# A change to a kernel

A Trainium2 kernel in raw Bass. Each change is traced through the code before it is run; then its result is given, and at the end why.

## The inputs

From the reference program:

~~~python
D_MODEL = 1024
BATCH = 1
SEQ = 512
DEPTH = 2
DEC_BATCH = 8
DEC_SEQ = 1
PAST_LEN = 512
PAGE_SIZE = 128
DEPTH_A = DEPTH // 2
DEPTH_B = DEPTH - DEPTH_A
A_HEAD = 64
A_HEADS = D_MODEL // A_HEAD
LORA_DECAY = 64
LORA_AAA = 64
LORA_MV = 32
LORA_GATE = 160
LNX_EPS = 64e-5
WINDOWS = (128, 512, 2048)
DILATIONS = (1, 4, 16)
N_GROUPS_B = len(WINDOWS)
B_HEAD = 64
B_HEADS_PER_GROUP = D_MODEL // B_HEAD
B_KV_HEADS = 4
B_REP = B_HEADS_PER_GROUP // B_KV_HEADS
QBLOCK = 128
N_BUCKETS = 32
MAX_DISTANCE = 2048
MOE_GROUPS = 4
MOE_EXPERTS_PER_GROUP = 4
MOE_EXPERTS = MOE_GROUPS * MOE_EXPERTS_PER_GROUP
MOE_TOP_K = 2
MOE_HIDDEN = 512
ALPHA = (2.0 * DEPTH) ** 0.25
BETA = (8.0 * DEPTH) ** -0.25
LN_EPS = 1e-5
kernel_name = 'yoco_rwkv7_dilated_hmoe_step'
~~~

The reference program's inputs, by name, type and shape:

~~~text
x_prompt: float32 [1, 512, 1024]
x_sample: float32 [8, 1, 1024]
state_a_wkv: float32 [1, 8, 16, 64, 64]
state_a_shift: float32 [1, 8, 1024]
cache_kv_g0: float32 [8, 128, 2, 4, 64]
cache_kv_g1: float32 [8, 512, 2, 4, 64]
cache_kv_g2: float32 [8, 512, 2, 4, 64]
ln_g: float32 [2, 2, 1024]
ln_b: float32 [2, 2, 1024]
a_mu: float32 [1, 6, 1024]
a_w_rkv: float32 [1, 3, 1024, 1024]
a_w0: float32 [1, 1024]
a_w1: float32 [1, 1024, 64]
a_w2: float32 [1, 64, 1024]
a_a0: float32 [1, 1024]
a_a1: float32 [1, 1024, 64]
a_a2: float32 [1, 64, 1024]
a_v0: float32 [0, 1024]
a_v1: float32 [0, 1024, 32]
a_v2: float32 [0, 32, 1024]
a_g1: float32 [1, 1024, 160]
a_g2: float32 [1, 160, 1024]
a_k_k: float32 [1, 1024]
a_k_a: float32 [1, 1024]
a_r_k: float32 [1, 16, 64]
a_lnx_g: float32 [1, 1024]
a_lnx_b: float32 [1, 1024]
a_w_o: float32 [1, 1024, 1024]
b_w_kv: float32 [1024, 3, 2, 4, 64]
b_w_q: float32 [1, 1024, 3072]
b_w_o: float32 [1, 1024, 1024]
rel_bias: float32 [32, 48]
moe_w_gc: float32 [2, 1024, 4]
moe_b_gc: float32 [2, 4]
moe_w_gf: float32 [2, 1024, 4, 4]
moe_b_gf: float32 [2, 4, 4]
moe_w_gate: float32 [2, 16, 1024, 512]
moe_w_up: float32 [2, 16, 1024, 512]
moe_w_down: float32 [2, 16, 512, 1024]
~~~

## The kernel

This version passes the check below. Parts that the changes do not touch are left out, as marked.

~~~python
import math
from contextlib import ExitStack
import numpy as np
import concourse.bass as bass
from concourse import mybir
F32 = mybir.dt.float32
I32 = mybir.dt.int32
U32 = mybir.dt.uint32
ACT = mybir.ActivationFunctionType
ALU = mybir.AluOpType
AX = mybir.AxisListType.X
D = 1024
SEQ = 512
REQ = 8
ROWS = SEQ + REQ
TILES = 5
KT = D // 128
HALF = ROWS // 2
HEADS = 16
HD = 64
PAIRS = HEADS // 2
CHUNK = 64
CHUNKS = SEQ // CHUNK
EXPERTS = 16
GROUPS = 4
HIDDEN = 512
ALPHA = 4.0 ** 0.25
LN_EPS = 1e-5
LNX_EPS = 64e-5
KVH = 4
REP = 4
NEG = -1.0e30
DECAY = -math.exp(-0.5)
RING = 6
# ... lines 35 to 42 left out
def tile_rows(t):
    return 128 if t < 4 else REQ
RKV_END = 12
TIME_OUT_END = RKV_END + 4
MOE0_END = TIME_OUT_END + 6 * EXPERTS
KV_END = MOE0_END + 6
ATT_OUT_END = KV_END + 16
MOE1_END = ATT_OUT_END + 6 * EXPERTS
# ... lines 51 to 57 left out
        self.at, self.parts, self.n = {}, [], 0
    def add(self, name, a):
        full = np.zeros((128, a.shape[1]), np.float32)
        full[:a.shape[0]] = a
        self.at[name] = (self.n, a.shape[1])
        self.parts.append(full)
        self.n += a.shape[1]
# ... lines 65 to 81 left out
    own = [(0, True)] * 3
# ... lines 83 to 119 left out
class Core:
    def __init__(self, nc, stack, io):
        self.nc, self.io, self.stack = nc, io, stack
        self.names = 0
        self.layout = constants()
        self.banks = [stack.enter_context(nc.psum_tensor(f"bank{i}", [128, 512], F32)) for i in range(8)]
# ... lines 126 to 130 left out
        self.slot_free = nc.alloc_semaphore("weight_slot_free")
# ... lines 132 to 142 left out
        self.used = 0
    def sem(self, name):
        self.names += 1
        self.phase.append(self.nc.alloc_semaphore(f"{name}_{self.names}"))
        return self.phase[-1]
# ... lines 148 to 151 left out
    def sb(self, stack, name, shape, dt=F32):
        self.names += 1
        return stack.enter_context(self.nc.sbuf_tensor(f"{name}_{self.names}", shape, dt))
# ... lines 155 to 157 left out
    def c(self, name, rows=128):
        at, n = self.layout.at[name]
        return self.const[0:rows, at:at + n]
    def att(self, table, name, rows=128):
        layout, tile = table
        at, n = layout.at[name]
# ... lines 164 to 177 left out
    def take_chunk(self, pe):
        i = self.used
        pe.wait_ge(self.landed[self.slot_of[i]], self.lands_at[i])
        self.used += 1
        return self.slots[self.slot_of[i]]
def columns(w, at, n=256):
    return w.rearrange("(k p) n -> p k n", p=128)[:, :, at:at + n]
def as_k(n):
    return lambda slot: slot[:, 0:8 * n].rearrange("p (k n) -> p k n", k=8)
class Feed:
    def __init__(self, core, chunks):
        self.core, self.chunks = core, chunks
    def upto(self, sp, used_here, stop, pool=range(RING)):
        core = self.core
        while core.issued < stop and core.held_by[core.oldest(pool)] < core.used_at_block + used_here:
            view, src = self.chunks[core.issued]
            core.load_chunk(sp, view, src, pool)
def to_feature_major(core, rows, feats, feed=None, wait=None):
    nc, ps = core.nc, core.banks
    turned, copied = core.sem("turned"), core.sem("turn_copied")
    core.used_at_block = core.used
    with nc.Block() as block:
        @block.sync
        def _(sp):
            if feed:
                feed.upto(sp, 0, RKV_END)
        @block.tensor
        def _(pe):
            for b in range(2 * TILES):
                tile, half = divmod(b, 2)
                n = tile_rows(tile)
                if b >= 8:
                    pe.wait_ge(copied, b - 7)
                for q in range(4):
                    kt = 4 * half + q
                    ins = pe.transpose(ps[b % 8][:, q * 128:q * 128 + n], rows[0:n, tile, kt * 128:(kt + 1) * 128],
                                       core.c("ident")[0:n, 0:n])
                ins.then_inc(turned, 1)
        @block.vector
        def _(dve):
            for b in range(2 * TILES):
                tile, half = divmod(b, 2)
                n = tile_rows(tile)
                dve.wait_ge(turned, b + 1)
                src = ps[b % 8][:, :].rearrange("p (q t) -> p q t", q=4)[:, :, 0:n]
                dve.tensor_copy(feats[:, 4 * half:4 * half + 4, tile * 128:tile * 128 + n], src).then_inc(copied, 1)
def time_mix_projections(core, vecs, out, kk, feed, low_dram):
    nc, ps, io = core.nc, core.banks, core.io
    with ExitStack() as own:
# ... lines 227 to 233 left out
        order = ("r", "w", "a", "g", "k", "v")
# ... lines 235 to 237 left out
        second, low = room[:, 1040:1040 + D], room[:, 2064:2064 + ROWS]
        g1 = room[:, 2584:2584 + 1280].rearrange("p (k n) -> p k n", k=KT)
        low_ga, low_gb = room[:, 0:ROWS], room[0:32, ROWS:2 * ROWS]
        half = lambda h: slice(h * HALF, (h + 1) * HALF)
        pair = lambda job, h: ps[2 * (job % 4) + h]
        upper, lower = slice(0, 64), slice(64, 128)
        S = core.sem
        ident_in, x_in, shift_in, vectors_in = S("ident_landed"), [S(f"x_landed{t}") for t in range(TILES)], S("shift_landed"), S("vectors_landed")
        const_in, small_in = S("const_landed"), S("lowrank_weights_landed")
        turned, kept_lo, kept_hi, vec_turned, vec_kept, sh_turned = (
            S("x_turned"), S("x_copied_low"), S("x_copied_high"), S("vectors_turned"), S("vectors_copied"), S("shift_turned"))
        edge, delta_made, mixed, mix_used = S("delta_edge"), S("delta_made"), S("mix_ready"), S("mix_used")
        mm, ev = S("product_ready"), S("product_evacuated")
# ... lines 251 to 255 left out
        core.used_at_block = core.used
        with nc.Block() as block:
# ... lines 258 to 286 left out
            def _(pool):
                for l in range(2):
                    pool.dma_start(core.router[:, l, :, 0:4], io["moe_w_gc"][l].rearrange("(k p) g -> p k g", p=128)).then_inc(core.router_landed, 16)
                    pool.dma_start(core.router[:, l, :, 4:20], io["moe_w_gf"][l].rearrange("(k p) g e -> p k (g e)", p=128)).then_inc(core.router_landed, 16)
                    pool.dma_start(core.router_bias[:, l, 0:4], io["moe_b_gc"][l:l + 1].to_broadcast([128, 4])).then_inc(core.router_landed, 16)
                    pool.dma_start(core.router_bias[:, l, 4:20], io["moe_b_gf"][l:l + 1].rearrange("o g e -> o (g e)").to_broadcast([128, 16])).then_inc(core.router_landed, 16)
# ... lines 293 to 406 left out
                def turn(t):
                    n = tile_rows(t)
                    dve.wait_ge(turned, t + 1)
                    src = ps[2 * (t % 4)][:, :].rearrange("p (q t) -> p q t", q=4)[:, :, 0:n]
                    dve.tensor_copy(x[:, 0:4, t * 128:t * 128 + n], src).then_inc(kept_lo, 1)
# ... lines 412 to 470 left out
            def _(act):
                act.dma_start(vrows[0:48, :], io["a_mu"][0].rearrange("c (k p) -> (c k) p", p=128)).then_inc(vectors_in, 16)
                at = 48
                for name in ("a_w0", "a_a0", "a_k_k", "a_k_a", "a_r_k", "a_lnx_g", "a_lnx_b"):
                    src = io[name][0]
                    src = src.rearrange("(k a) b -> k (a b)", a=2) if name == "a_r_k" else src.rearrange("(k p) -> k p", p=128)
                    act.dma_start(vrows[at:at + 8, :], src).then_inc(vectors_in, 16)
                    at += 8
                for t in range(TILES):
                    n = tile_rows(t)
                    act.wait_ge(turned, t + 1)
                    src = ps[2 * (t % 4) + 1][:, :].rearrange("p (q t) -> p q t", q=4)[:, :, 0:n]
# ... lines 483 to 526 left out
def time_mix_chunks(core, f, kk):
    nc, ps, io = core.nc, core.banks, core.io
    QUADS = PAIRS // 2
    with ExitStack() as own:
# ... lines 531 to 551 left out
        PIECE = HD // 8
        st = [core.sb(own, f"state{i}", [128, PIECE, HD])[:, :, :] for i in range(2)]
# ... lines 554 to 566 left out
        S = core.sem
# ... lines 568 to 579 left out
        rows = (slice(0, 64), slice(64, 128))
        ident = core.c("ident")
        over = lambda name, shape: core.c(name).rearrange("p (o t) -> p o t", o=1).to_broadcast([128] + shape)
        over2 = lambda name: core.c(name).rearrange("p (o u t) -> p o u t", o=1, u=1).to_broadcast([128, QUADS, 2, CHUNK])
        at = lambda c: slice(c * CHUNK, (c + 1) * CHUNK)
# ... lines 585 to 592 left out
        with nc.Block() as block:
# ... lines 594 to 789 left out
                def add(k, l):
                    dve.wait_ge(d_ready, 5 * k + l)
                    for hp in range(2):
                        t = blocks(Tt[k % 2][:, :, hp], l, 1)
                        dve.tensor_tensor(t, t, packed(piece(hp, 256, 32), l), ALU.subtract).then_inc(tt_new, 1)
# ... lines 795 to 880 left out
            def _(act):
# ... lines 882 to 888 left out
                def copy_t(k, l):
                    act.wait_ge(t_turned, 5 * k + l)
                    src = ps[2][:, :].rearrange("p (q t) -> p q t", q=PAIRS)
# ... lines 892 to 923 left out
                def copy_vector(n):
                    act.wait_ge(vec_turned, n + 1)
                    for h in range(2):
                        act.activation(halves[2 * n + h][0:REQ], ps[5 + h][0:REQ, :], ACT.Exp if names[n][0] == "w" else ACT.Copy,
                                       scale=DECAY if names[n][0] == "w" else 1.0).then_inc(vec_copied, 1)
# ... lines 929 to 998 left out
        copied, stored = core.sem("state_copied"), core.sem("state_stored")
        back, turned = core.sem("step_y_landed"), core.sem("step_y_turned")
        with nc.Block() as block:
            @block.tensor
            def _(pe):
                for p in range(PAIRS):
                    ins = pe.transpose(ps[p // 4][0:64, (p % 4) * 128:(p % 4) * 128 + 128], M[:, p], core.c("ident"))
                ins.then_inc(done, 1)
                pe.wait_ge(back, 16)
                for kt in range(KT):
                    ins = pe.transpose(ps[2][:, kt * 8:kt * 8 + 8], yrows[:, kt * 128:(kt + 1) * 128], ident[0:REQ, 0:REQ])
                ins.then_inc(turned, 1)
            @block.vector
            def _(dve):
                dve.wait_ge(done, 1)
                for b in range(2):
                    ins = dve.tensor_copy(Sout[:, 4 * b:4 * b + 4], ps[b][0:64, :].rearrange("p (q s) -> p q s", q=4))
                    ins.then_inc(copied, 1)
                dve.wait_ge(turned, 1)
                dve.tensor_copy(f["w"][:, :, SEQ:ROWS], ps[2][:, 0:64].rearrange("p (k r) -> p k r", k=KT))
            @block.sync
            def _(sp):
                sp.dma_start(yrows, y_dram).then_inc(back, 16)
                sp.wait_ge(copied, 2)
                out = core.io["wkv_prompt"][0, 0].rearrange("h i j -> i h j")
                sp.dma_start(out, Sout.rearrange("i q (e j) -> i (q e) j", e=2)).then_inc(stored, 16)
                sp.wait_ge(stored, 16)
def time_mix_gate(core, vecs, f, kk, rows, feed, low_dram):
    nc, ps, io = core.nc, core.banks, core.io
    y, yc, root, r, k, v = f["w"], f["a"], kk, f["r"], f["k"], f["v"]
    with ExitStack() as own:
        g2a, g2b = core.sb(own, "g2a", [128, D])[:, :], core.sb(own, "g2b", [32, D])[:, :]
        low_a, low_b = core.sb(own, "low_a", [128, ROWS])[:, :], core.sb(own, "low_b", [32, ROWS])[:, :]
        half = lambda h: slice(h * HALF, (h + 1) * HALF)
        S = core.sem
        low_in, rows_in = S("gate_weights_landed"), S("rows_landed")
        scaled, product = S("r_scaled"), S("rk_product")
# ... lines 1036 to 1039 left out
        core.used_at_block = core.used
        with nc.Block() as block:
            @block.sync
            def _(sp):
                sp.dma_start(low_a, low_dram[0:128]).then_inc(low_in, 16)
                sp.dma_start(low_b, low_dram[128:160]).then_inc(low_in, 16)
                sp.dma_start(g2a, io["a_g2"][0, 0:128]).then_inc(low_in, 16)
                sp.dma_start(g2b, io["a_g2"][0, 128:160]).then_inc(low_in, 16)
                feed.upto(sp, 0, TIME_OUT_END)
                for t in range(4):
                    sp.dma_start(rows[:, t, :], io["x_prompt"][0, t * 128:(t + 1) * 128, :]).then_inc(rows_in, 16)
                sp.dma_start(rows[0:REQ, 4, :], io["x_sample"].rearrange("b s d -> (b s) d")).then_inc(rows_in, 16)
                sp.wait_ge(rows_in, 80)
            @block.gpsimd
            def _(pool):
                for kt in range(KT):
                    pool.tensor_tensor(r[:, kt], r[:, kt], vecs[:, 80 + kt:81 + kt].to_broadcast([128, ROWS]), ALU.mult).then_inc(scaled, 1)
                    pool.wait_ge(scaled, kt + 1)
                    pool.tensor_tensor(r[:, kt], r[:, kt], k[:, kt], ALU.mult).then_inc(product, 1)
            @block.tensor
            def _(pe):
# ... lines 1061 to 1080 left out
                def gate(kt):
# ... lines 1082 to 1089 left out
                    cols = slice(kt * 128, (kt + 1) * 128)
# ... lines 1091 to 1106 left out
            def _(act):
# ... lines 1108 to 1119 left out
                def roots(lo):
                    for kt in range(lo, lo + 4):
                        act.wait_ge(logged, kt + 1)
                        act.activation(root[:, kt], root[:, kt], ACT.Exp, scale=-0.5).then_inc(rooted, 1)
# ... lines 1124 to 1132 left out
            def _(dve):
                def weigh(kt):
                    dve.wait_ge(summed, kt + 1)
                    for h in range(2):
                        ins = dve.tensor_tensor(v[:, kt, half(h)], ps[2 + h][:, 0:HALF], v[:, kt, half(h)], ALU.mult)
                    ins.then_inc(bonus, 1)
                def finish(kt):
                    dve.wait_ge(rooted, kt + 1)
                    dve.scalar_tensor_tensor(yc[:, kt], yc[:, kt], vecs[:, 88 + kt:89 + kt], root[:, kt], ALU.mult, ALU.mult).then_inc(part, 1)
# ... lines 1142 to 1146 left out
                    for h in range(2):
                        ins = dve.tensor_tensor(y[:, kt, half(h)], ps[2 * gate_pair(kt) + h][:, 0:HALF], yc[:, kt, half(h)], ALU.mult)
                    ins.then_inc(done, 1)
                for kt in range(KT):
                    weigh(kt)
                    if kt >= 4:
# ... lines 1153 to 1204 stand in the diff
    with ExitStack() as own:
        gain = core.sb(own, "gain", [128, D])
        shift = core.sb(own, "shift", [128, D])
        stats = core.sb(own, "stats", [128, TILES, 2, 6])
        mv = core.sb(own, "mv", [128, TILES, 4])
        got, st, root = core.sem("norm_weights"), core.sem("norm_stats"), core.sem("norm_root")
        scaled, final, out = core.sem("norm_scaled"), core.sem("norm_final"), core.sem("norm_stored")
        ag = core.sem("norm_aggregated")
        if combine:
            plan, results = combine, core.expert_out
            pair = [core.sb(own, f"pair{t}", [128, 2, D]) for t in range(TILES)]
            gat, sums = [core.sem(f"pair_gathered{t}") for t in range(TILES)], core.sem("combine_sums")
        core.used_at_block = core.used
        with nc.Block() as block:
            @block.scalar
            def _(act):
                act.dma_start(gain[:, :], io["ln_g"][layer, which:which + 1, :].to_broadcast([128, D])).then_inc(got, 16)
                act.dma_start(shift[:, :], io["ln_b"][layer, which:which + 1, :].to_broadcast([128, D])).then_inc(got, 16)
                for t in range(TILES):
                    n = tile_rows(t)
                    act.wait_ge(ag, 2 * t + 2)
                    act.activation(mv[0:n, t, 2:3], mv[0:n, t, 3:4], ACT.Ln).then_inc(root, 1)
                    act.wait_ge(root, 2 * t + 1)
                    act.activation(mv[0:n, t, 2:3], mv[0:n, t, 2:3], ACT.Exp, scale=-0.5).then_inc(root, 1)
            @block.vector
            def _(dve):
                def statistics(t):
# ... lines 1232 to 1239 left out
                    for h in range(2):
                        dve.bn_stats(stats[0:n, t, h, :], rows[0:n, t, h * 512:(h + 1) * 512]).then_inc(st, 1)
                    dve.wait_ge(st, 2 * t + 2)
                    dve.bn_aggr(mv[0:n, t, 0:2], stats[0:n, t].rearrange("p a b -> p (a b)")).then_inc(ag, 1)
                    dve.wait_ge(ag, 2 * t + 1)
                    dve.tensor_scalar(mv[0:n, t, 3:4], mv[0:n, t, 1:2], LN_EPS, None, ALU.add).then_inc(ag, 1)
                def centre(t):
                    n = tile_rows(t)
                    if t == 0:
                        dve.wait_ge(got, 32)
                    dve.scalar_tensor_tensor(rows[0:n, t, :], rows[0:n, t, :], mv[0:n, t, 0:1], gain[0:n, :], ALU.subtract, ALU.mult).then_inc(scaled, 1)
                def normalise(t):
                    n = tile_rows(t)
                    dve.wait_ge(root, 2 * t + 2)
                    dve.wait_ge(scaled, t + 1)
                    dve.scalar_tensor_tensor(final_rows[0:n, t, :], rows[0:n, t, :], mv[0:n, t, 2:3], shift[0:n, :], ALU.mult, ALU.add).then_inc(final, 1)
# ... lines 1256 to 1266 left out
            def _(pool):
                if combine:
                    for t in range(TILES):
                        n = tile_rows(t)
                        for k in range(2):
                            pool.indirect_dma_start(out=pair[t][0:n, k, :], out_offset=None, in_=results,
                                                    in_offset=bass.IndirectOffsetOnAxis(ap=plan["slots"][0:n, k, t:t + 1], axis=0)).then_inc(gat[t], 16)
            @block.sync
            def _(sp):
                count = 0
                if then:
                    feed, stop = then
                    for t in range(TILES):
                        sp.wait_ge(gat[t], 32)
                    feed.upto(sp, 0, stop)
                for t in range(TILES):
                    sp.wait_ge(final, t + 1)
                    for dst in stores(t):
                        sp.dma_start(dst, final_rows[0:tile_rows(t), t, :]).then_inc(out, 16)
                        count += 16
                if count:
                    sp.wait_ge(out, count)
def query_chunk(w, g, a, b):
    views, parts = [], []
    for r in range(2):
        for nb in range(2):
            at = g * D + ((2 * a + nb) * REP + 2 * b + r) * HD
# ... lines 1294 to 1311 left out
def expert_layer(core, rows, x, layer, plan, feed, stop):
    nc, ps, io = core.nc, core.banks, core.io
    with ExitStack() as own:
        extra = core.sb(own, "ring_extra", [128, EXTRA, SLOT])
        core.slots = core.slots[0:RING] + [extra[:, i] for i in range(EXTRA)]
        every = range(RING + EXTRA)
        wr, br = core.router[:, layer], core.router_bias[:, layer]
# ... lines 1319 to 1323 left out
        at = core.sb(own, "at", [128, TILES, 16])
# ... lines 1325 to 1327 left out
        xe = [core.sb(own, f"xe{i}", [128, D]) for i in range(2)]
# ... lines 1329 to 1331 left out
        hT = core.sb(own, "hT", [128, SUBS, 128])
        lgT = xT[:, :, :].rearrange("p k t -> p (k t)")
        over = hid[:, :, :].rearrange("p u k -> p (u k)")[:, 0:112].rearrange("p (e k) -> p e k", e=16)
        ge = hT[:, :, :].rearrange("p u k -> p (u k)")[:, 0:16 * SPILLS].rearrange("p (w e) -> p w e", e=16)
# ... lines 1336 to 1342 stand in the diff
        gu, sd, gd, hd = core.sem("gate_up"), core.sem("sigmoid"), core.sem("gated"), core.sem("hidden")
        ht, hc = core.sem("hidden_turned"), core.sem("hidden_copied")
        yd, yc, ys = core.sem("down"), core.sem("down_copied"), [core.sem(f"down_stored{i}") for i in range(2)]
        v = {n: core.sem("spill_" + n) for n in ("x_turned", "x_copied", "gate_up", "sigmoid", "gated", "hidden",
                                                 "turned", "h_copied", "down", "y_copied", "stored", "slot_free", "x_landed", "passed")}
        v_landed = [core.sem(f"spill_weights_landed{j}") for j in range(2)]
        core.used_at_block = core.used
# ... lines 1350 to 1354 left out
        with nc.Block() as block:
            @block.vector
            def _(dve):
# ... lines 1358 to 1360 left out
                    if name:
                        steps[name] = count["n"]
                    dve.wait_ge(d, count["n"])
                def by_tile(a):
# ... lines 1365 to 1375 stand in the diff
                step(dve.tensor_reduce(L[:, 0:4, :], ps[2][:, :].rearrange("p (t g c) -> p t c g", t=4, g=4)[:, :, 0:20, :], AX, ALU.add))
                dve.wait_ge(lt, 2)
                step(dve.tensor_reduce(L[0:REQ, 4, :], ps[3][0:REQ, 0:128].rearrange("p (g c) -> p c g", g=4)[:, 0:20, :], AX, ALU.add))
                dve.wait_ge(core.router_landed, 16 * 8)
# ... lines 1380 to 1384 left out
                step(dve.tensor_tensor(g[:, :, :, 1], Lg, s[:, :, 0:1].to_broadcast([128, TILES, 4]), ALU.subtract), "group_logits")
                step(dve.scalar_tensor_tensor(g[:, :, :, 0], g[:, :, :, 1], 0.0, rank4, ALU.is_ge, ALU.mult))
                step(dve.tensor_reduce(s[:, :, 1:2], g[:, :, :, 0], AX, ALU.max))
                step(dve.tensor_tensor(g[:, :, :, 0], g[:, :, :, 0], s[:, :, 1:2].to_broadcast([128, TILES, 4]), ALU.is_lt))
                other = g[:, :, :, 0:1].to_broadcast([128, TILES, 4, 4])
# ... lines 1390 to 1454 left out
                with dve.Fori(0, SPILLS) as i:
                    with dve.If(i < n):
# ... lines 1457 to 1465 left out
                        for u in range(2):
                            dve.wait_ge(v["turned"], 2 * i + u + 1)
# ... lines 1468 to 1477 left out
            def _(sp):
# ... lines 1479 to 1482 left out
                half = lambda slot, m: slot[:, 1024 * m:1024 * m + 1024].rearrange("p (k n) -> p k n", k=2)
                sp.wait_ge(d, steps["plan"])
                n = spills(sp)
                with sp.Fori(0, SPILLS) as i:
                    with sp.If(i < n):
                        e = sp.value_load(plan["expert"][0:1, bass.ds(i, 1)], min_val=0, max_val=EXPERTS - 1)
                        pick = lambda w: w[bass.ds(e, 1)].rearrange("o p k n -> (o p) k n")
                        for j in range(4):
                            sp.wait_ge(v["slot_free"], 6 * i + j + 1)
                            sp.dma_start(half(v_ring[j % 2], 0), pick(gate)[:, 2 * j:2 * j + 2]).then_inc(v_landed[j % 2], 16)
                            sp.dma_start(half(v_ring[j % 2], 1), pick(up)[:, 2 * j:2 * j + 2]).then_inc(v_landed[j % 2], 16)
# ... lines 1494 to 1497 left out
                        for j in range(2):
                            sp.wait_ge(v["slot_free"], 6 * i + 4 + j + 1)
                            sp.dma_start(v_ring[j].rearrange("p (k n) -> p k n", k=2), pick(down)[:, 2 * j:2 * j + 2]).then_inc(v_landed[j], 16)
# ... lines 1501 to 1511 stand in the diff
                act.activation(g[:, :, :, 2], g[:, :, :, 1], ACT.Exp).then_inc(ex, 1)
                act.wait_ge(d, steps["pair_logit"])
                act.activation(s[:, :, 7:8], s[:, :, 5:6], ACT.Exp).then_inc(ex, 1)
# ... lines 1515 to 1518 left out
                with act.Fori(0, SPILLS) as i:
                    with act.If(i < n):
# ... lines 1521 to 1524 left out
                        for u in range(2):
                            act.wait_ge(v["down"], 2 * i + u + 1)
                            act.activation(v_y[:, u], ps[3 + u][:, 0:256], ACT.Copy).then_inc(v["y_copied"], 1)
# ... lines 1528 to 1538 left out
                def results(e):
                    if e >= 2:
                        act.wait_ge(ys[e % 2], 64 * (e // 2))
                    for u in range(SUBS):
                        i = SUBS * e + u
                        act.wait_ge(yd, i + 1)
                        act.activation(yo[e % 2][:, u], ps[3 + i % 2][:, 0:256], ACT.Copy).then_inc(yc, 1)
# ... lines 1546 to 1553 left out
                        results(e - 1)
                for b in range(2):
                    act.wait_ge(ys[b], 64 * (EXPERTS // 2))
                act.wait_ge(v["stored"], 64 * n + 64)
# ... lines 1558 to 1574 stand in the diff
                        for q in range(4):
                            ins = pe.matmul(ps[h][32 * q:32 * q + 32, 0:HALF], wr[:, 2 * q + j, :], x[:, 2 * q + j, h * HALF:(h + 1) * HALF],
                                            start=j == 0, stop=j == 1)
                    ins.then_inc(lg, 1)
                pe.wait_ge(lgc, 2)
                for t in range(TILES):
                    n = tile_rows(t)
                    ins = pe.transpose(ps[2 + t // 4][0:n, (t % 4) * 128:(t % 4) * 128 + 128], lgT[:, t * 128:t * 128 + n], core.c("ident"))
# ... lines 1583 to 1595 left out
                def turn_hidden(e, u):
# ... lines 1597 to 1600 left out
                    pe.transpose(ps[7][:, 128 * u:128 * u + 128], hid[:, u], core.c("ident")).then_inc(ht, 1)
                pe.sem_inc(v["x_turned"], 1)
                pe.sem_inc(v["slot_free"], 2)
                pe.wait_ge(d, steps["plan"])
                n = spills(pe)
                with pe.Fori(0, SPILLS) as i:
                    with pe.If(i < n):
# ... lines 1608 to 1612 left out
                        for j in range(4):
# ... lines 1614 to 1621 left out
                            pe.drain().then_inc(v["slot_free"], 1)
                        for u in range(2):
                            pe.wait_ge(v["hidden"], 2 * i + u + 1)
                            pe.transpose(ps[turned_in[u]][:, 0:128], hid[:, u], core.c("ident")).then_inc(v["turned"], 1)
# ... lines 1626 to 1683 left out
            def _(pool):
                for k in range(2):
                    pool.wait_ge(d, steps[f"slots{k}"])
                    for t in range(TILES):
                        n = tile_rows(t)
                        pool.indirect_dma_start(out=core.expert_in, out_offset=bass.IndirectOffsetOnAxis(ap=plan["slots"][0:n, k, t:t + 1], axis=0),
                                                in_=rows[0:n, t, :], in_offset=None).then_inc(scat, 16)
                pool.wait_ge(scat, 16 * 2 * TILES)
                for e in range(EXPERTS):
                    if e >= 2:
                        pool.wait_ge(xt, 2 * (e - 2) + 2)
                    pool.dma_start(xe[e % 2][0:CAP, :], core.expert_in[CAP * e:CAP * e + CAP, :]).then_inc(xl[e % 2], 16)
        core.slots = core.slots[0:RING]
# ... lines 1697 to 1701 left out
        norm_rows(core, rows, layer, 1, stores, plan, then=(feed, next_stop))
def shared_kv(core, x, feed, kF, v0, vcl, bias):
    nc, ps, io = core.nc, core.banks, core.io
    outs = (io["kv_g0_prompt"], io["kv_g1_prompt"], io["kv_g2_prompt"])
    souts = (io["kv_g0_sample"], io["kv_g1_sample"], io["kv_g2_sample"])
    core.used_at_block = core.used
    with ExitStack() as own:
        kv = core.sb(own, "kv", [128, TILES, 1536])
        mm, ev, tr, tc = core.sem("kv_product"), core.sem("kv_copied"), core.sem("k_turned"), core.sem("k_copied")
        st, vl = core.sem("kv_stored"), core.sem("v_landed")
        req, req_added = core.sem("kv_request_product"), core.sem("kv_request_added")
        with nc.Block() as block:
            @block.gpsimd
            def _(pool):
                bias.store(pool)
            @block.sync
            def _(sp):
                feed.upto(sp, 6, KV_END)
                feed.upto(sp, 6, KV_END + 2, range(2))
                sp.wait_ge(st, 16 * 12)
                for g in range(2):
                    for c in range(4):
                        src = outs[1 + g][0].rearrange("(i c) s n d -> c i s (n d)", c=4)[c, :, 1, :]
                        sp.dma_start(vcl[:, g, c, :], src).then_inc(vl, 16)
                sp.wait_ge(vl, 128)
# ... lines 1727 to 1755 left out
            def _(act):
# ... lines 1757 to 1762 left out
                for g in range(3):
                    for t in range(TILES):
                        if g == 0 and t < 3:
                            continue
                        src = kv[0:tile_rows(t), t, g * 512:(g + 1) * 512]
                        if t == 4:
                            dst = souts[g].rearrange("r o s n d -> r (o s n d)")
                        else:
                            at = 0 if g == 0 else t * 128
# ... lines 1772 to 1793 left out
class BiasTables:
    def __init__(self, core, ac, rel):
        self.core, self.ac, self.rel = core, ac, rel
# ... lines 1797 to 1807 left out
        for g, (lo, hi, _) in enumerate(self.parts):
# ... lines 1809 to 1813 left out
        for g, (lo, hi, _) in enumerate(self.parts):
            dve.tensor_copy(self.v[:, lo:hi], self.core.banks[g][0:HEADS, 0:hi - lo])
    def store(self, pool):
        for g, (lo, hi, _) in enumerate(self.parts):
            src = self.v[:, lo:hi].rearrange("h (o x) -> h o x", o=1).to_broadcast([HEADS, 32, hi - lo])
# ... lines 1819 to 1831 left out
def decode_and_prompt_attention(core, ac, qF, kF, v0, vcl, rel, bias, z, feed, rows):
    nc, ps, io = core.nc, core.banks, core.io
# ... lines 1834 to 1836 left out
    core.used_at_block = core.used
    by_row = lambda slot: slot.rearrange("p (r c) -> p r c", r=REQ)
    KT = core.slots[2].rearrange("p (j k) -> p j k", j=16)
# ... lines 1840 to 1843 left out
    with ExitStack() as own:
# ... lines 1845 to 1856 left out
        mm, ev = core.sem("q_product"), core.sem("q_copied")
        kl, vl = [core.sem(f"keys_landed{g}") for g in range(3)], [core.sem(f"values_landed{g}") for g in range(3)]
        spread, blank, bp, bt = core.sem("rel_spread"), core.sem("masked_q_blank"), core.sem("dec_bias"), core.sem("dec_bias_copied")
        kt, kc, qb, sr = core.sem("keys_turned"), core.sem("keys_copied"), core.sem("masked_q"), core.sem("dec_scores")
# ... lines 1861 to 1864 left out
        tu, pc, od, zc, back = core.sem("turned"), core.sem("turned_copied"), core.sem("out_ready"), core.sem("out_kept"), core.sem("rows_back")
        with nc.Block() as block:
            @block.sync
            def _(sp):
                for g in range(3):
                    src = caches[g].rearrange("r (k e) s n d -> e k r s (n d)", e=(1, 4, 16)[g])[0, :, :, 0, :]
# ... lines 1871 to 1886 left out
            def _(pool):
                for g in range(3):
                    src = caches[g].rearrange("r (k e) s n d -> e k r s (n d)", e=(1, 4, 16)[g])[0, :, :, 1, :]
                    pool.wait_ge(kt, (4, 8, 9)[g])
                    pool.dma_start(values[g][0:nk[g], :, :], src).then_inc(vl[g], 16)
                for g in range(3):
                    own_v = souts[g][:, 0, 1].rearrange("r n d -> r (n d)").rearrange("r (o c) -> r o c", o=1).to_broadcast([REQ, REQ, 256])
                    pool.dma_start(values[2][32 + REQ * g:32 + REQ * g + REQ, :, :], own_v).then_inc(vl[2], 16)
            @block.tensor
            def _(pe):
# ... lines 1897 to 1960 left out
                def turn(p):
# ... lines 1962 to 1976 left out
                def out(p):
# ... lines 1978 to 1981 left out
                    for s in range(2):
                        pe.wait_ge(pc, 2 * p + s + 1)
                        n = 2 * a + s
                        cols = slice(64 * n, 64 * n + 64)
# ... lines 1986 to 2038 left out
            def _(dve):
# ... lines 2040 to 2046 left out
                def mask_queries(g):
                    dve.wait_ge(ev, 8 * g + 8)
                    src = qF[:, :, g, 4 * SEQ:4 * ROWS].rearrange("p a (r c) -> p a r c", r=REQ)
                    dve.tensor_copy(qm[:, :, :].rearrange("p a (r x) -> p a r x", r=REQ)[:, :, :, 0:4], src).then_inc(qb, 1)
                def soften(p):
                    a, c, j = pairs[p]
                    lo, w, at = 128 if j == 0 else 0, 32 * (j + 1), bias.far_at[j]
# ... lines 2054 to 2070 left out
                def scale(p):
# ... lines 2072 to 2077 left out
                def keep(p):
                    a, c, j = pairs[p]
                    dve.wait_ge(od, p + 1)
                    dst = z[:, 4 * a:4 * a + 4, c + 128 * j:c + 128 * j + 128:4].rearrange("p (s h) i -> p s i h", s=2)
                    dve.tensor_copy(dst, ps[6][:, 0:128].rearrange("p (s i h) -> p s i h", s=2, i=32)).then_inc(zc, 1)
# ... lines 2083 to 2133 left out
            def _(act):
# ... lines 2135 to 2144 left out
                for job in range(24):
# ... lines 2146 to 2149 left out
                    for h in range(2):
                        src = ps[2 * (job % 3) + h]
                        act.activation(by_class[:, :, 2 * h:2 * h + 2], src[:, 0:256].rearrange("p (j i c) -> p c j i", j=2, c=4), ACT.Copy, scale=HD ** -0.5)
                    act.activation(own_rows, src[:, 256:264], ACT.Copy, scale=HD ** -0.5).then_inc(ev, 1)
                for k in range(-2, P):
# ... lines 2155 to 2161 left out
                    if k == 1:
                        act.wait_ge(rs, 1)
                        act.activation(Ar[:, :], Ar[:, :], ACT.Exp, bias=mr[:, 0:1], scale=-1.0, accum_out=mr[:, 1:2]).then_inc(rx, 1)
def attention(core, x, feed, rows):
    nc, io = core.nc, core.io
    with ExitStack() as s1:
# ... lines 2168 to 2175 left out
        got, one, made = core.sem("attention_constants_landed"), core.sem("one_row"), core.sem("bias_product")
        with ExitStack() as s2:
            bias.place_vectors(s2)
            with nc.Block() as block:
                @block.sync
                def _(sp):
                    sp.dma_start(ac[1][:, :], io["att_const"]).then_inc(got, 16)
                    sp.dma_start(rel[0:32, :, :], io["rel_bias"].rearrange("b (g h) -> b g h", g=3)).then_inc(got, 16)
                @block.tensor
                def _(pe):
                    pe.wait_ge(got, 32)
                    pe.wait_ge(one, 1)
                    bias.products(pe, made)
                @block.vector
                def _(dve):
                    dve.memset(rel[32:33, :, :], 1.0).then_inc(one, 1)
                    bias.evacuate(dve, made)
            shared_kv(core, x, feed, kF, v0, vcl, bias)
        decode_and_prompt_attention(core, ac, qF, kF, v0, vcl, rel, bias, x, feed, rows)
OUTS = [
    ("y_prompt", (1, SEQ, D)), ("y_sample", (REQ, 1, D)),
    ("wkv_prompt", (1, 1, HEADS, HD, HD)), ("shift_prompt", (1, 1, D)),
    ("kv_g0_prompt", (1, 128, 2, KVH, HD)), ("kv_g1_prompt", (1, SEQ, 2, KVH, HD)), ("kv_g2_prompt", (1, SEQ, 2, KVH, HD)),
    ("wkv_sample", (1, REQ, HEADS, HD, HD)), ("shift_sample", (1, REQ, D)),
    ("kv_g0_sample", (REQ, 1, 2, KVH, HD)), ("kv_g1_sample", (REQ, 1, 2, KVH, HD)), ("kv_g2_sample", (REQ, 1, 2, KVH, HD)),
]
def program(nc, io):
    with ExitStack() as st:
        core = Core(nc, st, io)
        vecs = core.sb(st, "vecs", [128, 104])
        low = nc.sbuf_base
        kvw = io["b_w_kv"].rearrange("d g s n h -> d (g s n h)")
        chunks = [(as_k(256), columns(io["a_w_rkv"][0, j], 256 * q)) for j in (0, 1, 2) for q in range(4)]
        chunks += [(as_k(256), columns(io["a_w_o"][0], 256 * q)) for q in range(4)]
        chunks += expert_chunks(io, 0)
        chunks += [(as_k(256), columns(kvw, 256 * q)) for q in range(6)]
        chunks += [query_chunk(io["b_w_q"][0], g, a, b) for g in range(3) for a in range(2) for b in range(2)]
        chunks += [(as_k(256), columns(io["b_w_o"][0], 256 * q)) for q in range(4)]
        chunks += expert_chunks(io, 1)
# ... lines 2215 to 2220 stand in the diff
                kk = core.sb(s2, "kk", [128, KT, ROWS])
                low_dram = core.dram("gate_low", [160, ROWS])
                time_mix_projections(core, vecs, f, kk, feed, low_dram)
                core.next_phase()
                time_mix_chunks(core, f, kk)
# ... lines 2226 to 2236 stand in the diff
            moe(core, rows, x, 0, to_table, feed, MOE0_END, KV_END)
            to_feature_major(core, rows, x)
            core.next_phase()
        rows = nc.alloc_sbuf_tensor_at("rows_again", [128, TILES, D], F32, offset=nc.sbuf_base)
        with ExitStack() as s1:
# ... lines 2242 to 2249 stand in the diff
            core.next_phase()
_INS = ["x_prompt", "x_sample", "state_a_wkv", "state_a_shift", "cache_kv_g0", "cache_kv_g1", "cache_kv_g2",
        "ln_g", "ln_b", "a_mu", "a_w_rkv", "a_w0", "a_w1", "a_w2", "a_a0", "a_a1", "a_a2", "a_g1", "a_g2",
        "a_k_k", "a_k_a", "a_r_k", "a_lnx_g", "a_lnx_b", "a_w_o", "b_w_kv", "b_w_q", "b_w_o", "rel_bias",
# ... lines 2254 to 2258 left out
    arrays, io = {}, {}
# ... lines 2260 to 2264 left out
        io[name] = nc.dram_tensor(f"in_{name}", a.shape, mybir.dt.from_np(a.dtype), kind="ExternalInput").ap()
    for name, shape in OUTS:
        io[name] = nc.dram_tensor(f"out_{name}", shape, F32, kind="ExternalOutput").ap()
# ... lines 2268 to 2270 left out
~~~

## The check

Each version is built for the chip and then run in the instruction-level simulator with its race detector on. The run must end, and the outputs must be finite and agree with the reference within bounds. A version can fail by a data race, a semaphore race, a deadlock, NaN or inf, wrong values, a read of memory that it has not written, or a refusal by the build. The simulator fills memory that was never written with NaN and refuses most reads of bytes that still belong to an earlier tile.

## Change 1, to the kernel above

~~~diff
--- before.py
+++ after.py
@@ -1153,52 +1153,121 @@
                         finish(kt - 4)
                 for kt in range(4, KT):
                     finish(kt)
-def request_products(pe, bank, x, w):
+def request_products(pe, bank, x, w, at=0):
     for half in range(2):
         for g in range(4):
             kt = 4 * half + g
-            ins = pe.matmul(bank[32 * g:32 * g + REQ, 0:256], x[:, kt, SEQ:ROWS], w[:, kt, :], start=half == 0, stop=half == 1)
+            ins = pe.matmul(bank[32 * g:32 * g + REQ, at:at + 256], x[:, kt, SEQ:ROWS], w[:, kt, :], start=half == 0, stop=half == 1)
     return ins
-def output_rows(core, z, rows, feed, stop):
-    nc, ps = core.nc, core.banks
-    mm, ev = core.sem("out_product"), core.sem("out_added")
-    req, req_added = core.sem("request_product"), core.sem("request_added")
-    core.used_at_block = core.used
-    with nc.Block() as block:
-        @block.sync
-        def _(sp):
-            feed.upto(sp, 4, stop)
-        @block.tensor
-        def _(pe):
-            job = 0
-            for q in range(4):
-                w = as_k(256)(core.take_chunk(pe))
+def output_norm(core, z, rows, layer, feed, stop, final_rows, x):
+    nc, ps, io = core.nc, core.banks, core.io
+    order = (4, 0, 1, 2, 3)
+    with ExitStack() as own:
+        gain, shift = core.sb(own, "gain", [128, D]), core.sb(own, "shift", [128, D])
+        stats, mv = core.sb(own, "stats", [128, TILES, 2, 6]), core.sb(own, "mv", [128, TILES, 4])
+        S = core.sem
+        mm, added, req, req_added = S("out_product"), S("out_added"), S("request_product"), S("request_added")
+        got, st, ag, root = S("norm_weights"), S("norm_stats"), S("norm_aggregated"), S("norm_root")
+        scaled, final, turned, kept = S("norm_scaled"), S("norm_final"), S("rows_turned"), S("turned_kept")
+        half = lambda h: slice(512 * h, 512 * h + 512)
+        core.used_at_block = core.used
+        with nc.Block() as block:
+            @block.sync
+            def _(sp):
+                feed.upto(sp, 4, stop)
+            @block.tensor
+            def _(pe):
+                def turn(i):
+                    t = order[i]
+                    n = tile_rows(t)
+                    pe.wait_ge(final, i + 1)
+                    if i:
+                        pe.wait_ge(kept, 2 * i)
+                    for kt in range(KT):
+                        ins = pe.transpose(ps[6 + kt // 4][:, (kt % 4) * 128:(kt % 4) * 128 + n], final_rows[0:n, t, kt * 128:(kt + 1) * 128],
+                                           core.c("ident")[0:n, 0:n])
+                        if kt % 4 == 3:
+                            ins.then_inc(turned, 1)
+                w = [as_k(256)(core.take_chunk(pe)) for _ in range(4)]
+                for q in range(4):
+                    request_products(pe, ps[4 + q // 2], z, w[q], 256 * (q % 2)).then_inc(req, 1)
                 for t in range(4):
-                    if job >= 6:
-                        pe.wait_ge(ev, job - 5)
-                    for kt in range(KT):
-                        ins = pe.matmul(ps[job % 6][:, 0:256], z[:, kt, t * 128:(t + 1) * 128], w[:, kt, :], start=kt == 0, stop=kt == KT - 1)
-                    ins.then_inc(mm, 1)
-                    job += 1
-                if q >= 2:
-                    pe.wait_ge(req_added, 4 * (q - 1))
-                request_products(pe, ps[6 + q % 2], z, w).then_inc(req, 1)
-                pe.drain().then_inc(core.slot_free, 1)
-        @block.vector
-        def _(dve):
-            for q in range(4):
-                cols = slice(q * 256, (q + 1) * 256)
+                    if t >= 2:
+                        pe.wait_ge(added, 2 * (t - 1))
+                    for q in range(4):
+                        at = 256 * (q % 2)
+                        for kt in range(KT):
+                            ins = pe.matmul(ps[2 * (t % 2) + q // 2][:, at:at + 256], z[:, kt, t * 128:(t + 1) * 128], w[q][:, kt, :],
+                                            start=kt == 0, stop=kt == KT - 1)
+                        if q % 2:
+                            ins.then_inc(mm, 1)
+                    if t == 3:
+                        pe.drain().then_inc(core.slot_free, 4)
+                    turn(t)
+                turn(4)
+            @block.vector
+            def _(dve):
+                def add_requests():
+                    for h in range(2):
+                        dve.wait_ge(req, 2 * h + 2)
+                        r = rows[0:REQ, 4, half(h)]
+                        dve.scalar_tensor_tensor(r, r, ALPHA, ps[4 + h][0:REQ, :], ALU.mult, ALU.add).then_inc(req_added, 1)
+                        for g in range(1, 4):
+                            dve.wait_ge(req_added, 4 * h + g)
+                            dve.tensor_tensor(r, r, ps[4 + h][32 * g:32 * g + REQ, :], ALU.add).then_inc(req_added, 1)
+                        dve.wait_ge(req_added, 4 * h + 4)
+                        dve.bn_stats(stats[0:REQ, 4, h, :], r).then_inc(st, 1)
+                def add(t):
+                    for h in range(2):
+                        dve.wait_ge(mm, 2 * t + h + 1)
+                        r = rows[:, t, half(h)]
+                        dve.scalar_tensor_tensor(r, r, ALPHA, ps[2 * (t % 2) + h][:, :], ALU.mult, ALU.add).then_inc(added, 1)
+                        dve.wait_ge(added, 2 * t + h + 1)
+                        dve.bn_stats(stats[:, t, h, :], r).then_inc(st, 1)
+                def normalise(i):
+                    t = order[i]
+                    n = tile_rows(t)
+                    dve.wait_ge(st, 2 * i + 2)
+                    dve.bn_aggr(mv[0:n, t, 0:2], stats[0:n, t].rearrange("p a b -> p (a b)")).then_inc(ag, 1)
+                    dve.wait_ge(ag, 2 * i + 1)
+                    dve.tensor_scalar(mv[0:n, t, 3:4], mv[0:n, t, 1:2], LN_EPS, None, ALU.add).then_inc(ag, 1)
+                    if i == 0:
+                        dve.wait_ge(got, 32)
+                    r = rows[0:n, t, :]
+                    dve.scalar_tensor_tensor(r, r, mv[0:n, t, 0:1], gain[0:n, :], ALU.subtract, ALU.mult).then_inc(scaled, 1)
+                    dve.wait_ge(root, 2 * i + 2)
+                    dve.wait_ge(scaled, i + 1)
+                    dve.scalar_tensor_tensor(final_rows[0:n, t, :], r, mv[0:n, t, 2:3], shift[0:n, :], ALU.mult, ALU.add).then_inc(final, 1)
+                add_requests()
+                normalise(0)
                 for t in range(4):
-                    job = 4 * q + t
-                    dve.wait_ge(mm, job + 1)
-                    r = rows[:, t, cols]
-                    dve.scalar_tensor_tensor(r, r, ALPHA, ps[job % 6][:, 0:256], ALU.mult, ALU.add).then_inc(ev, 1)
-                dve.wait_ge(req, q + 1)
-                r = rows[0:REQ, 4, cols]
-                dve.scalar_tensor_tensor(r, r, ALPHA, ps[6 + q % 2][0:REQ, 0:256], ALU.mult, ALU.add).then_inc(req_added, 1)
-                for g in range(1, 4):
-                    dve.wait_ge(req_added, 4 * q + g)
-                    dve.tensor_tensor(r, r, ps[6 + q % 2][32 * g:32 * g + REQ, 0:256], ALU.add).then_inc(req_added, 1)
+                    add(t)
+                    normalise(t + 1)
+                dve.wait_ge(turned, 9)
+                dve.tensor_copy(x[:, 0:4, 3 * 128:4 * 128], ps[6][:, :].rearrange("p (q t) -> p q t", q=4)).then_inc(kept, 1)
+            @block.scalar
+            def _(act):
+                def roots(i):
+                    t = order[i]
+                    n = tile_rows(t)
+                    act.wait_ge(ag, 2 * i + 2)
+                    act.activation(mv[0:n, t, 2:3], mv[0:n, t, 3:4], ACT.Ln).then_inc(root, 1)
+                    act.wait_ge(root, 2 * i + 1)
+                    act.activation(mv[0:n, t, 2:3], mv[0:n, t, 2:3], ACT.Exp, scale=-0.5).then_inc(root, 1)
+                def keep(i, h):
+                    t = order[i]
+                    n = tile_rows(t)
+                    act.wait_ge(turned, 2 * i + h + 1)
+                    src = ps[6 + h][:, :].rearrange("p (q t) -> p q t", q=4)[:, :, 0:n]
+                    act.activation(x[:, 4 * h:4 * h + 4, t * 128:t * 128 + n], src, ACT.Copy).then_inc(kept, 1)
+                act.dma_start(gain[:, :], io["ln_g"][layer, 0:1, :].to_broadcast([128, D])).then_inc(got, 16)
+                act.dma_start(shift[:, :], io["ln_b"][layer, 0:1, :].to_broadcast([128, D])).then_inc(got, 16)
+                roots(0)
+                for i in range(1, TILES):
+                    keep(i - 1, 0)
+                    keep(i - 1, 1)
+                    roots(i)
+                keep(4, 1)
 def norm_rows(core, rows, layer, which, stores, combine=None, final_rows=None, then=None):
     nc, io = core.nc, core.io
     final_rows = rows if final_rows is None else final_rows
@@ -1336,7 +1405,6 @@
         yo = [core.sb(own, f"yo{i}", [128, SUBS, 256]) for i in range(2)]
         v_x, v_y = core.sb(own, "spill_x", [128, D]), core.sb(own, "spill_y", [128, 2, 256])
         v_ring = [core.sb(own, f"spill_ring{i}", [128, SLOT]) for i in range(2)]
-        turned, copied = core.sem("turned"), core.sem("turn_copied")
         lg, lgc, lt = core.sem("logits"), core.sem("logits_copied"), core.sem("logits_turned")
         d, ex, rk, scat = core.sem("route_dve"), core.sem("route_exp"), core.sem("ranks"), core.sem("rows_scattered")
         xl, xt, xc = [core.sem(f"expert_rows_landed{i}") for i in range(2)], core.sem("x_turned"), core.sem("x_copied")
@@ -1365,11 +1433,6 @@
                     return a.rearrange("p (o e) -> p o e", o=1).to_broadcast([128, TILES, a.shape[1]])
                 step(dve.memset(L[:, 4, :], 0.0))
                 step(dve.memset(at[:, 0, :], 0.0))
-                for b in range(0, 2 * TILES, 2):
-                    tile, n = b // 2, tile_rows(b // 2)
-                    dve.wait_ge(turned, b + 1)
-                    src = ps[b % 8][:, :].rearrange("p (q t) -> p q t", q=4)[:, :, 0:n]
-                    dve.tensor_copy(x[:, 0:4, tile * 128:tile * 128 + n], src).then_inc(copied, 1)
                 dve.wait_ge(lg, 1)
                 dve.tensor_copy(lgT[:, 0:HALF], ps[0][:, 0:HALF]).then_inc(lgc, 1)
                 dve.wait_ge(lt, 1)
@@ -1501,11 +1564,6 @@
                 feed.upto(sp, 6 * EXPERTS, stop, every)
             @block.scalar
             def _(act):
-                for b in range(1, 2 * TILES, 2):
-                    tile, n = b // 2, tile_rows(b // 2)
-                    act.wait_ge(turned, b + 1)
-                    src = ps[b % 8][:, :].rearrange("p (q t) -> p q t", q=4)[:, :, 0:n]
-                    act.activation(x[:, 4:8, tile * 128:tile * 128 + n], src, ACT.Copy).then_inc(copied, 1)
                 act.wait_ge(lg, 2)
                 act.activation(lgT[:, HALF:ROWS], ps[1][:, 0:HALF], ACT.Copy).then_inc(lgc, 1)
                 act.wait_ge(d, steps["group_logits"])
@@ -1558,17 +1616,6 @@
                 act.sem_inc(v["passed"], 1)
             @block.tensor
             def _(pe):
-                for b in range(2 * TILES):
-                    tile, half = divmod(b, 2)
-                    n = tile_rows(tile)
-                    if b >= 8:
-                        pe.wait_ge(copied, b)
-                    for q in range(4):
-                        kt = 4 * half + q
-                        ins = pe.transpose(ps[b % 8][:, q * 128:q * 128 + n], rows[0:n, tile, kt * 128:(kt + 1) * 128],
-                                           core.c("ident")[0:n, 0:n])
-                    ins.then_inc(turned, 1)
-                pe.wait_ge(copied, 2 * TILES)
                 pe.wait_ge(core.router_landed, 16 * 8)
                 for h in range(2):
                     for j in range(2):
@@ -2215,6 +2262,7 @@
         assert len(chunks) == MOE1_END
         feed = Feed(core, chunks)
         home = nc.alloc_sbuf_tensor_at("rows_home", [128, TILES, D], F32, offset=low + 4 * KT * ROWS)
+        early = nc.alloc_sbuf_tensor_at("x_early", [128, KT, ROWS], F32, offset=low)
         with ExitStack() as s1:
             f = {n: core.sb(s1, n, [128, KT, ROWS]) for n in "rkvaw"}
             with ExitStack() as s2:
@@ -2226,11 +2274,11 @@
                 core.next_phase()
                 rows = core.sb(s2, "rows", [128, TILES, D])
                 time_mix_gate(core, vecs, f, kk, rows, feed, low_dram)
-                output_rows(core, f["w"], rows, feed, MOE0_END)
-                norm_rows(core, rows, 0, 0, lambda t: [], final_rows=home)
+                output_norm(core, f["w"], rows, 0, feed, MOE0_END, home, early)
                 core.next_phase()
         to_table = lambda t: [core.table[t * 128:t * 128 + tile_rows(t), :]]
-        x = core.sb(st, "x", [128, KT, ROWS])
+        core.sb(st, "x_room", [128, KT, ROWS])
+        x = early
         with ExitStack() as s1:
             core.sb(s1, "rows_fence", [128, TILES, D])
             rows = home
@@ -2242,8 +2290,7 @@
             attention(core, x, feed, rows)
             core.sb(s1, "rows_fence", [128, TILES, D])
             core.next_phase()
-            output_rows(core, x, rows, feed, MOE1_END)
-            norm_rows(core, rows, 1, 0, lambda t: [])
+            output_norm(core, x, rows, 1, feed, MOE1_END, rows, x)
             core.next_phase()
             yp, ys = io["y_prompt"][0], io["y_sample"].rearrange("r o d -> r (o d)")
             moe(core, rows, x, 1, lambda t: [yp[t * 128:(t + 1) * 128, :] if t < 4 else ys], feed, MOE1_END, MOE1_END)
~~~

### Trace

1. Hunks in order.
 - `request_products` gains `at=0` and writes `bank[32g:32g+8, at:at+256]`.
 - `output_rows` is replaced by `output_norm`: twelve semaphores, `gain`, `shift`, `stats`, `mv`, PSUM banks 0-3 (products), 4-5 (requests), 6-7 (transposes). It writes `rows`, `final_rows` and `x`.
 - `expert_layer` loses `turned`, `copied` and its ten transposes with their DVE and ACT copies.
 - `program` adds `early` at `low`, reserves `x_room`, sets `x = early`, and calls `output_norm` twice, the second time with `z`, `x` the same tensor and `final_rows` the same as `rows`.

2. Request products. Does the second use of a bank spoil the first? q=0 writes bank 4 columns 0-255, q=1 columns 256-511, with `start=half == 0`. The Trainium skill's PSUM page says `first_mm` clears the written-bits of the whole bank in the written quadrants, not the data. All eight matmuls of q=0 precede q=1 on PE, which completes matmuls in order, so no group is open when the bits are cleared. Both sums survive. q=2,3 do the same in bank 5.

3. DVE reading them: `dve.wait_ge(req, 2 * h + 2)`. h=0 waits 2, so bank 4 is finished and PE is on bank 5. h=1 waits 4. `req_added` runs 1,2,3,4, then 5..8; the waits `4h+g` and `4h+4` are 1,2,3,4 and 5,6,7,8, all on the instruction just before. Operands are one SBUF and one PSUM, so the one-PSUM-input rule holds. `bn_stats` sees 512 elements, as `norm_rows` gives it.

4. Tile products. t=0 fills bank 0 (q=0,1) and bank 1 (q=2,3); `mm` becomes 1, 2. t=1 fills banks 2, 3; `mm` 3, 4. t=2 returns to banks 0, 1 after `added >= 2`, which is both halves of tile 0; t=3 waits 4, tile 1. DVE `add(t)` waits 2t+1 and 2t+2 and reads `2*(t%2)+h`. When DVE reads bank 0, PE is in bank 1 or beyond. The start of q=1 inside bank 0 comes after q=0's chain of eight ended, so no partial sum is lost.

5. Normalisation counts. `st` reaches 2 after the requests and 2t+4 after tile t; `normalise(i)` waits 2i+2 with i=t+1: 4, 6, 8, 10. `ag` is raised twice per trip and waited at 2i+1 by DVE and 2i+2 by ACT. `root` likewise. The in-place `scaled` write follows `bn_stats` through `st`; its `mv` mean follows `ag`; `final` follows `root` and `scaled`. `got >= 32` is the full count of two DMAs. No same-engine dependency is left without a wait.

6. Is there a cycle among PE, DVE and ACT? ACT does roots(0), keep(0), roots(1), keep(1), and so on. PE: tile 0, turn(0) waits `final 1`, needing roots(0) only. DVE adds tile 0 (`mm` 1, 2 are already issued before turn(0)), then normalise(1) needs roots(1), behind keep(0), which needs turn(0): available. PE tile 1, turn(1) waits `final 2`, `kept 2`: available. Middle trip: tile 2 waits `added 2`, done before normalise(1); turn(2) waits `final 3`, which needs roots(2) behind keep(1), fed by turn(1). Last: turn(4) waits `final 5`, needing add(3) (`mm` 7, 8) and roots(4) behind keep(3), fed by turn(3). `kept 8` comes from keep(3). The chain advances every time.

7. Banks 6 and 7. turn(i) raises `turned` to 2i+1 after bank 6 and 2i+2 after bank 7. ACT reads bank 6 at 2i+1 while PE writes bank 7. turn(i+1) waits `kept` 2i+2, so both were read. For i=4 DVE waits 9 and reads bank 6 into tile 3 columns 384-511, and ACT `keep(4, 1)` waits 10 and reads bank 7. The two write different k-halves of `x`. Can DVE's `kept` increment satisfy an earlier wait? It follows `turned 9`, itself after the last wait on `kept`, so it cannot.

8. Second call, `z` is `x`. Does a keep overwrite columns PE still needs? keep(0) writes columns 512-519, after turn(0), after every request product. keep(1) writes tile 0 after turn(1), which follows products of tiles 0 and 1. keep(4) writes tile 3 after turn(4). PE completes in program order, so each overwritten column was already consumed. `final_rows` as `rows` is in place per tile; PE reads it after `final`, and nothing rewrites it.

9. First call, addresses. A feature tensor is 16,640 bytes; `early` covers `f["r"]`. `home` starts 16,640 later and is 20,480 long, covering `k` and part of `v`. `f["w"]`, the operand, starts at 66,560. No overlap with live reads; `r`, `k`, `v` served the previous block. Afterwards `x_room` takes 16,640 bytes at `low`, and `rows_fence` lands on `home`, so neither is reused by later allocations while layer 0's `moe` runs. `rows_again` starts after `x_room`, as it did after `x`. Scratch is the same four tensors `norm_rows` held at the same depth, so space does not grow.

10. Weight ring. PE now holds four chunks until tile 3: `pe.drain().then_inc(core.slot_free, 4)`. Could SP be unable to load the fourth before a release? The gate block calls `feed.upto(sp, 0, TIME_OUT_END)`, and six slots held chunks below 12, so 12-15 go to four distinct slots. In `output_norm`, SP issues 16 and 17 without needing these, then waits for the release. In layer 1, the guard `held_by < used_at_block + used_here` stops any w_o chunk from displacing another before this block, and here `oldest(pool)` ranges over all six slots. The attention feed lines and `load_chunk` are left out. An amount above one on a PE drain: the Trainium skill's Key Constraints state compute semaphores step by 1, yet the passing code has `pe.sem_inc(v["slot_free"], 2)`, a different instruction. A small doubt about the builder stays open; waits are thresholds, so a jump of four satisfies each.

11. Removed transposes. The visible waits on `turned` and `copied` went with them. `x` now comes from `output_norm`, in an earlier block, before the router matmuls. Bank 0 and 1 writes there have no earlier user in the block. `step` counts do not change. Whether a left-out line names `turned` or `copied` cannot be seen. Layer 0's closing `to_feature_major` stays, so attention still gets its input.

12. Weighing. Counts, banks and addresses agree at first, middle and last trips. The riskiest new access is ACT's write of `x` over its own operand `z` in layer 1; it is closed by `turn(t)` standing after tile t's products while it turns tile t-1, with `act.wait_ge(turned, 2 * i + h + 1)`. What is left is the drain's increment of four and unseen lines. The forecast is a pass.

Verdict before the run: it passes the check (chance of passing: 85 in 100).

### Result

The version passed the check. It also gave the right result on a Trainium2 chip.

## Why change 1 passed

A near version read memory that it had not written, or went out of bounds:

~~~text
RuntimeError: Attempt to read data for sbuf tensor x_172 (id: 59) accessed memory that's potentially conflicting with
  - x_early_50 (line 2265, 
~~~

From that version to this one:

~~~diff
--- before.py
+++ after.py
@@ -2278,5 +2278,6 @@
                 core.next_phase()
         to_table = lambda t: [core.table[t * 128:t * 128 + tile_rows(t), :]]
-        x = core.sb(st, "x", [128, KT, ROWS])
+        core.sb(st, "x_room", [128, KT, ROWS])
+        x = early
         with ExitStack() as s1:
             core.sb(s1, "rows_fence", [128, TILES, D])
~~~

The rule is in the message: the simulator refuses most reads through one tensor handle of bytes that another handle wrote, so a matching address is not enough.

The change moves the filling of layer 0's `x` into `output_norm`. There `keep` and the last `dve.tensor_copy` write through `early`, allocated at `offset=low`. The block in `expert_layer` that used to fill `x` from `rows` is removed, so the router matmuls now read bytes written under the name `x_early`.

In the near version, `x = core.sb(st, "x", [128, KT, ROWS])` made a second handle after those writes, and its read is refused as `x_172` conflicting with `x_early_50`. The passing version keeps the reservation as `core.sb(st, "x_room", [128, KT, ROWS])`, which nothing accesses, and sets `x = early`. Writer and reader then share one handle, while `rows_fence` still starts after those 16,640 bytes, at `home`.

The message names both tensors but not the reading instruction, which is likely a router matmul. In the old kernel a new `x` was safe because `expert_layer` wrote it before reading. Whether the near version would harm a chip was not run; both handles likely start at `low`.

The trace in hindsight. Right forecast, but the risk shown by the near version was barely touched: step 9 compared addresses, and no step asked under which handle layer 0 reads `x`. Step 8's order for layer 1 holds.

Two false steps. Step 1, "its ten transposes": `range(2 * TILES)` times `range(4)` is 40 transposes in ten groups. Step 6, "needing roots(0) only": `final` 1 also stands behind `req` 4 and `got` 32; no cycle follows.

Step 10's "ranges over all six slots" is borne out by the printed default `pool=range(RING)`, and its guard is printed too; the attention block's feed calls, `oldest` and `load_chunk` rest on left-out lines. The result settles its doubt over `then_inc(core.slot_free, 4)`, which built and ran, and step 11's over unseen uses of `turned` and `copied`.

To carry over. When a change moves a tensor's producer ahead of its allocation by aliasing an address, check that the later reader uses the handle that was written, and that a separate reservation keeps other allocations off those bytes.
